# A change to a kernel

A Trainium2 kernel in raw Bass. Each change is traced through the code before it is run; then its result is given, and at the end why.

## The inputs

From the reference program:

~~~python
D_MODEL = 1024
BATCH = 1
SEQ = 512
DEPTH = 1
CHUNK = 64
LEFT_CHUNKS = 8
BAND = (LEFT_CHUNKS + 1) * CHUNK
ATT_HEADS = 8
ATT_HEAD_DIM = 64
ATT_WIDTH = ATT_HEADS * ATT_HEAD_DIM
MAX_REL = 128
LRU_WIDTH = D_MODEL
LRU_BLOCKS = 16
LRU_BLOCK = LRU_WIDTH // LRU_BLOCKS
CONV_WIDTH = 4
LRU_C = 8.0
D_FF = 2816
N_SUB = 3
EPS = 1e-6
PROJ_SIZES = (ATT_WIDTH, ATT_WIDTH, ATT_WIDTH, LRU_WIDTH, LRU_WIDTH, D_MODEL, D_MODEL)
PROJ_WIDTH = sum(PROJ_SIZES)
DEPTH_2 = 2
GRID_W = 64
CTX_LEN = 256
HEAD_DIM = 64
ROPE_FREQS = HEAD_DIM // 4
ROPE_THETA = 10000.0
Q_BLOCK = 128
ATTN_SCALE = HEAD_DIM ** -0.5
FOURIER_GROUP_DIM = 64
FOURIER_GROUPS = (3 * D_MODEL // 8) // FOURIER_GROUP_DIM
FOURIER_WIDTH = FOURIER_GROUPS * FOURIER_GROUP_DIM
DIFF_HEADS = D_MODEL // 256
DIFF_QK_WIDTH = DIFF_HEADS * 2 * HEAD_DIM
DIFF_V_DIM = 2 * HEAD_DIM
DIFF_V_WIDTH = DIFF_HEADS * DIFF_V_DIM
GQA_Q_HEADS = D_MODEL // 128
GQA_GROUP = 4
GQA_KV_HEADS = GQA_Q_HEADS // GQA_GROUP
N_MOD = 6
def setup_inputs(seed=0):
    out = dict(first_inputs(seed))
    for name, value in second_inputs(seed + 1).items():
        if name != "x":
            out[name + "_2"] = value
    return out
def setup_inputs(seed=0):
    import zlib
    import numpy as np
    out = dict(_drawn_inputs(seed))
    spreads = {}
    factors = {'norm_post': 3.062,
     'conv_b': 3.051,
     'lru_ba': 8.0,
     'lru_bx': 8.0,
     'b_mod_2': 2.752,
     'g_pre_mix_2': 7.346,
     'g_post_mix_2': 7.45,
     'g_pre_mlp_2': 6.726,
     'g_post_mlp_2': 7.8,
     'q_norm_2': 8.0,
     'k_norm_2': 8.0,
     'diff_lambda_2': 3.195,
     'diff_subln_2': 8.0,
     'conv_dw_bias_2': 8.0,
     'conv_ln_g_2': 8.0,
     'conv_ln_b_2': 25.245}
    for name, (base, spread) in spreads.items():
        noise = np.random.default_rng([zlib.crc32(name.encode()), seed]).standard_normal(out[name].shape)
        drawn = base * np.exp(spread * noise) if base else spread * noise
        out[name] = __import__('jax').numpy.asarray(drawn.astype(out[name].dtype))
    for name, factor in factors.items():
        out[name] = (out[name] * factor).astype(out[name].dtype)
    return out
~~~

## The kernel

This version passes the check below. Parts that the changes do not touch are left out, as marked.

~~~python
from contextlib import ExitStack, contextmanager
import math
import numpy as np
import concourse.bass as bass
from concourse import mybir
F32 = mybir.dt.float32
F32R = mybir.dt.float32r
BF16 = mybir.dt.bfloat16
ACT = mybir.ActivationFunctionType
ALU = mybir.AluOpType
AX = mybir.AxisListType
P = 128
# ... lines 13 to 54 left out
    up = [[up_gu(wgu, c, 0), up_gu(wgu, c, 1)] for c in range(n)]
# ... lines 56 to 78 left out
    ps = cols_panels(w, 0, 512) + cols_panels(w, 1664, 2176) + cols_panels(w, 512, 1024) + merge(4480, v["w_br_diff_2"][l])
# ... lines 80 to 110 left out
    def up(self, kind, key=None, by=1):
        s = self.sem(kind)
        self.count[kind] += by
        if key is not None:
            self.name(kind, key, kind, self.count[kind])
        return s, by
# ... lines 117 to 131 left out
        before = dict(self.count)
# ... lines 133 to 147 left out
class Mlp:
    def __init__(self, name, gated, T, first, mod0, mods):
# ... lines 150 to 153 left out
        self.O = 2 * T // P
# ... lines 155 to 208 left out
def program(nc, ctx, io, C, first, n_panels, stop):
    sem, up, at, known = C.sem, C.up, C.at, C.known
# ... lines 211 to 229 left out
    with arena as s:
        y_whole = sb("y", [KD * TT], F32, s)
        with ExitStack() as s2:
            tmp = sb("tmp", [2, TT], F32, s2)
            dhi = sb("dhi", [2, 2, TT], F32R, s2)
            dlo = sb("dlo", [2, 2, TT], F32R, s2)
# ... lines 236 to 290 left out
            with ExitStack() as s3:
                aq = sb("aq", [4, TT], F32, s3)
                with ExitStack() as s4:
                    pt2 = sb("pt2", [6, L], F32, s4)
                with ExitStack() as s4:
                    gate_d = sb("gate_d", [4, TT], F32, s4)
                with ExitStack() as s4:
                    vp = sb("vp", [3, TT + 90], F32, s4)
                with ExitStack() as s4:
                    fl = sb("fl", [2, TT], F32R, s4)
                    csq = sb("csq", [2, TT], F32, s4)
                    cvs = sb("cvs", [3, TT], F32, s4)
            with ExitStack() as s3:
                gate2 = sb("gate2", [4, TT], F32, s3)
            with ExitStack() as s3:
                uf = sb("uf", [2, TT], F32, s3)
                fh = sb("fh", [2, TT], F32R, s3)
        with ExitStack() as s2:
            sb("ch_in_use", [3, TT], F32, s2)
            lnr = sb("lnr", [TT], F32, s2)
            sb("cl_in_use", [3, TT], F32, s2)
            spare = sb("spare", [TT], F32, s2)
        with ExitStack() as s2:
            mh = sb("mh", [KD, TT], F32R, s2)
            ml = sb("ml", [KD, TT], F32R, s2)
        uf_tile = [uf[:, 0, :], uf[:, 1, :], spare[:, :]]
        csq_tile = [csq[:, 0, :], csq[:, 1, :], lnr[:, :]]
    ps = ctx.enter_context(nc.psum_tensor("ps", [P, 8, 512], F32))
    y = y_whole[:, :].rearrange("p (k t) -> p k t", t=TT)
    yt = y_whole[:, :].rearrange("p (t d) -> p t d", d=D)
    def const(name):
        return cst[:, CST[name]:CST[name] + dict(CST_SIZES)[name]]
    def pcol(name, j, n=1):
        return par[:, PAR[name] + j:PAR[name] + j + n]
    def spans(T):
        return [(0, L), (L, TT)][:1 if T <= L else 2]
    def wide(bank, T):
        return ps[:, bank:bank + len(spans(T)), :].rearrange("p a n -> p (a n)")[:, 0:T]
    def lin(a, b, i):
        return a if i is None else i * b + a
    raw_loaded = [sem("raw_loaded0"), sem("raw_loaded1")]
    mod_loaded = [sem("mod_loaded0"), sem("mod_loaded1")]
    hi_ready, lo_ready, panel_used = sem("hi_ready"), sem("lo_ready"), sem("panel_used")
    mod_read, mod_used = sem("mod_read"), sem("mod_used")
    first = {**{n: 10 ** 6 for n in ("mix1", "ffn2", "mix2", "mlp1", "mix3", "mlp2")}, **first}
    MLPS = {"ffn1": Mlp("ffn1", True, L, first["ffn1"], 8, ((2, 2), 3, 4)),
            "ffn2": Mlp("ffn2", True, L, first["ffn2"], 36, ((), 2, 5)),
            "mlp1": Mlp("mlp1", False, TT, first["mlp1"], 56, ((0,), 2, 7)),
            "mlp2": Mlp("mlp2", False, L, first["mlp2"], 84, ((), 0, 7))}
    LAYER, TOKENS = {"mix2": 0, "mix3": 1}, {"mix2": TT, "mix3": L}
    BRANCHES = ("d", "g", "f", "c")
    DFT_PANELS = [(0, 1, 2), (0, 1)]
    DV_BANK, GK_BANK = [4, 5, 6, 7, 4, 5], 2
    GV_BANK = {TT: 6, L: 0}
    GQ_BANK = {TT: [0, 2, 6, 0], L: [0, 1, 6, 7]}
    ROWS = lambda st, tag: Rows(tag, TOKENS[st])
    LAST_UNIT = {(st, tag): len(ROWS(st, tag).units) - 1 for st in LAYER for tag in "dg"}
    SCORE_ORDER, TURN_ORDER = (2, 0, 1, 3), (1, 3, 0, 2)
    head_bank = lambda u, w: (3 * (u % 2) + (1, 2, 1, 0)[w - 1], 3 * P if w == 1 else 0)
    piece = lambda T: L if T <= L else LC
    pieces = lambda ap, T: ap.rearrange("p (c w) -> p c w", w=piece(T))
    padded = lambda n, T: vp[:, n, 0:T + 30 * (T // piece(T))].rearrange("p (c w) -> p c w", w=piece(T) + 30)
    gate_tile = lambda tag: gate_d if tag == "d" else gate2
    HEAD_TAGS = [("gq", 0), ("gq", 1), ("gq", 2), ("gq", 3), ("gk", 0)]
    head_no = HEAD_TAGS.index
    HST = lambda tag: 12 * (head_no(tag) % 2)
    ROW_COL = lambda r, j: 68 + 8 * (r % 2) + j
    l0, l1 = 2 * NM1, 2 * (NM1 + NM2)
    NORMS = {
        "n0": (None, (L, 0, 8, ("norm_pre", 0))),
        "n1": ((L, 16, 0.5, ("norm_post", 0)), (L, 24, 32, ("norm_pre", 8))),
        "n2": ((L, 40, 1.0, ("norm_post", 8)), (L, 48, 56, ("norm_pre", 16))),
        "n3": ((L, 64, 0.5, ("norm_post", 16)), (TT, l0, l0 + 8, ("g_pre_mix", 0))),
        "n4": ((TT, l0 + 16, 1.0, ("g_post_mix", 0)), (TT, l0 + 24, l0 + 32, ("g_pre_mlp", 0))),
        "n5": ((TT, l0 + 40, 1.0, ("g_post_mlp", 0)), (TT, l1, l1 + 8, ("g_pre_mix", 8))),
        "n6": ((L, l1 + 16, 1.0, ("g_post_mix", 8)), (L, l1 + 24, l1 + 32, ("g_pre_mlp", 8))),
        "n7": ((L, l1 + 40, 1.0, ("g_post_mlp", 8)), None),
    }
    TILES = lambda T: range(T // P)
    OUT_BANK = lambda T, half, t: 4 * half + t if T <= L else (6 * half + t) % 8
    group_of = lambda t: 0 if t < L // P else 1
    JUNK_BANK = {"n0": 4, "n4": 4}
    COND_ROWS = {"ffn1": ("n0", 0, 1), "ffn2": ("n2", 1, 3), "mlp1": ("n4", 1, 3)}
    LAST_BANKS = [2, 6, 4, 0]
    FIRST_MODS = [mraw[:, 0, :], mraw[:, 1, :]] + [y_whole[:, PANEL * n:PANEL * (n + 1)] for n in range(3)] + [mod5[:, :], mraw[:, 0, :], mraw[:, 1, :]]
    TURN_BANKS = {L: [(7,), (6,), (5,), (4,)], TT: [(6, 7), (4, 5)]}
    turn_banks = lambda st: [(6,), (5,), (4,)] if st == "n0" else TURN_BANKS[NORMS[st][1][0]]
    def norm_order(st):
        post, pre = NORMS[st]
        early = [t for t in TILES(pre[0] if pre else 0) if post and t >= post[0] // P]
        out = []
        last = (post or pre)[0] // P
        for n in range(last + 1):
            if n < last:
                out.append(("post" if post else "pre", n))
            if post and pre and n >= 1:
                out.append(("pre", n - 1))
            if n < len(early):
                out.append(("pre", early[n]))
        return out
    MOD_NEED = {"n0": [(0, 16, 8)], "n1": [(16, 72, 36)], "n3": [(72, 112, 56)], "n5": [(112, 168, 84)]}
    GROUPS = [(0, L), (L, TT)]
    def hi_by_vector(T, k):
        return k % 2 == 1 if T <= L else k % 4 != 0
    def next_panel(norm):
        return first[NEXT[norm]]
    def groups(T):
        return [g for g in enumerate(GROUPS) if g[1][1] <= T]
    ORDER = ["n0", "ffn1", "n1", "mix1", "n2", "ffn2", "n3", "mix2", "n4", "mlp1", "n5", "mix3", "n6", "mlp2", "n7"][:stop]
    NEXT = {"n0": "ffn1", "n1": "mix1", "n2": "ffn2", "n3": "mix2", "n4": "mlp1", "n5": "mix3", "n6": "mlp2"}
    AFTER = dict(zip(ORDER, ORDER[1:]))
    block = ctx.enter_context(nc.Block())
    @block.sync
    def _(sp):
        sp.dma_start(par[:, :], io["par"]).then_inc(*up("par_in", "all", 16))
        sp.dma_start(raw[:, 0, :], io["panels"][0]).then_inc(raw_loaded[0], 16)
        sp.dma_start(cst[:, :], io["cst"]).then_inc(*up("cst_in", "all", 16))
        sp.dma_start(xin[:, :, :], io["xT"].rearrange("(k p) t -> p k t", p=P)).then_inc(*up("xT_in", "all", 16))
        for k in range(6, 8):
            sp.wait_ge(*at(("first_added0", "first_read1")[k - 6], "all"))
            sp.dma_start(FIRST_MODS[k], io["mod_panels"][k]).then_inc(*up(f"first_mod{k}", "in", 16))
        sp.dma_start(raw[:, 1, :], io["panels"][1]).then_inc(raw_loaded[1], 16)
        with sp.Fori(1, n_panels // 2) as i:
            for s in range(2):
                sp.wait_ge(lo_ready, i * 2 + (s - 1))
                sp.dma_start(raw[:, s, :], io["panels"][i * 2 + s]).then_inc(raw_loaded[s], 16)
        for t in TILES(L):
            sp.wait_ge(*at("out_kept", t))
            sp.dma_start(io["outT"].rearrange("(k p) t -> p k t", p=P)[:, :, t * P:(t + 1) * P], xout[:, t, :, :]).then_inc(sem("stored"), 16)
        sp.wait_ge(sem("stored"), 16 * 4)
    @block.gpsimd
    def _(pool):
        def in_quarters(s):
            for q in range(4):
                c = slice(q * PANEL // 4, (q + 1) * PANEL // 4)
                ins = pool.tensor_tensor(wlo[:, s, c], raw[:, s, c], whi[:, s, c].bitcast(F32), ALU.subtract)
            ins.then_inc(lo_ready, 1)
        def low_part(p):
            pool.wait_ge(hi_ready, p + 1)
            in_quarters(p % 2)
        def low_parts(a, b):
            if a % 2 and a < b:
                low_part(a)
                a += 1
            if a + 1 < b:
                with pool.Fori(a // 2, b // 2) as i:
                    for s in range(2):
                        pool.wait_ge(hi_ready, i * 2 + (s + 1))
                        in_quarters(s)
                a = b - b % 2
            if a < b:
                low_part(a)
        done = 0
        for st in [s for s in ORDER if s in NORMS and NORMS[s][0]]:
            upto = next_panel(st) + 1 if st in NEXT else n_panels
            low_parts(done, upto)
            done = upto
    @block.scalar
    def _(act):
        already_split = set()
        def split(p, i=None, by=0):
            if p >= n_panels or (i is None and p in already_split):
                return
            already_split.add(p)
            act.wait_ge(raw_loaded[p % 2], lin(16 * (p // 2 + 1), 8 * by, i))
            if p >= 2:
                act.wait_ge(panel_used, lin(p - 1, by, i))
# ... lines 458 to 495 left out
        def norm_tail(st):
            pre = NORMS[st][1]
            if pre:
# ... lines 499 to 501 left out
                for k in range(KD):
# ... lines 503 to 507 left out
                    for dst, kind in ((whole,) if hi_by_vector(T, k) else ((hhi[:, k, :], "h_hi"), whole)):
                        for g, (a, b) in groups(T):
                            act.activation(dst[:, a:b], ps[:, bank + g, 0:b - a], ACT.Identity,
                                           bias=mods[:, pre[1] + k, g:g + 1],
                                           scale=v[:, 2 + g, k:k + 1]).then_inc(*up(kind, (st, k, g)))
            else:
                for t in TILES(L):
                    act.wait_ge(*at("x_turned", t))
                    act.activation(xout[:, t, :, :].rearrange("p k n -> p (k n)"), ps[:, LAST_BANKS[t]:LAST_BANKS[t] + 2, :].rearrange("p a n -> p (a n)"),
                                   ACT.Copy).then_inc(*up("out_kept", t))
        def mlp(m):
# ... lines 519 to 521 left out
            def units(c, p, i=None, mods=(0, 0)):
                for n in range(2):
# ... lines 524 to 544 left out
                    act.activation(dhi[:, c % 2, n, 0:T], tmp[:, n, 0:T], ACT.Copy).then_inc(*up("hid_hi"))
# ... lines 546 to 705 left out
        def mix2(st):
# ... lines 707 to 713 left out
            def keep_hi(tag, nt, dst, src):
                for k in range(nt):
                    act.wait_ge(*at("ready", X(tag, k)))
                    act.activation(dst[:, k, 0:T], src(k), ACT.Copy).then_inc(*up("c_hi", X(tag, k)))
# ... lines 718 to 926 left out
    def _(dve):
# ... lines 928 to 945 left out
        def keep_mods(k, n, i=None, by=0):
# ... lines 947 to 949 left out
            dst = mods[:, 2 * k:2 * k + 2 * n, 0:conds] if i is None else mods[:, t, 0:conds]
            dve.tensor_copy(dst, mring[:, 0:2 * n, 0:conds]).then_inc(*up("mods_kept"))
        def first_mod(k):
            dve.wait_ge(*at(f"first_mod{k}", "in"))
            for j in range(KD):
# ... lines 955 to 957 left out
                else:
                    ins = dve.scalar_tensor_tensor(acc, w, s, acc, ALU.mult, ALU.add)
# ... lines 960 to 962 left out
        def prepare(st):
            post, pre = NORMS[st]
            v = vec[:, int(st[1]) % 2, :, :]
            for t0, t1, n in MOD_NEED.get(st, ()):
                name, b0 = ("b_ada", t0) if t0 < 72 else ("b_mod", t0 - 72)
                if st == "n0":
                    dve.wait_ge(mod_used, n)
                else:
                    dve.wait_ge(sem("mods_kept"), C.count["mods_kept"])
                for c in range(1 if t0 < 72 else 2):
                    src = ps[:, 7, 2 * t0 + c:2 * t1 + c:2] if st == "n0" else mods[:, t0:t1, c]
                    chain(dve.tensor_tensor(mods[:, t0:t1, c], src, pcol(name, b0, t1 - t0), ALU.add))
            if post:
                T, tg, factor, (gain, j) = post
                for g, _ in groups(T):
                    dve.scalar_tensor_tensor(v[:, g, :], mods[:, tg:tg + KD, g], factor,
                                             pcol(gain, j, KD), ALU.mult, ALU.mult).then_inc(*up("gate_col", (st, g)))
            if pre:
                T, _, tsc, (gain, j) = pre
                for g, _ in groups(T):
                    dve.scalar_tensor_tensor(v[:, 2 + g, :], mods[:, tsc:tsc + KD, g], 1.0,
                                             pcol(gain, j, KD), ALU.add, ALU.mult).then_inc(*up("scale_col", (st, g)))
        def norm_stats(st, finish=None):
            post, pre = NORMS[st]
            ready = 0
            order = norm_order(st)
            for what, t in order:
                if what == "post":
                    if finish:
                        while ready <= min(t + 1, post[0] // P - 1):
                            finish(ready)
                            ready += 1
                    if t == 0:
                        dve.wait_ge(*at("gate_rows", st))
                    dve.wait_ge(*at("ss", (st, "post", t)))
                    dve.tensor_tensor(yt[:, t, :], yt[:, t, :], grow[:, group_of(t), :], ALU.mult).then_inc(*up("gated_y", (st, t)))
                    dve.wait_ge(*at("root", (st, "post", t)))
                    chain(dve.reciprocal(stat[:, 0, t:t + 1], stat[:, 0, t:t + 1]))
                    dve.wait_ge(*at("gated_y", (st, t)))
                    dve.scalar_tensor_tensor(x[:, t, :], yt[:, t, :], stat[:, 0, t:t + 1], x[:, t, :], ALU.mult, ALU.add)\
                       .then_inc(*up("x_new", (st, t)))
                else:
                    dve.wait_ge(*at("root", (st, "pre", t)))
                    chain(dve.reciprocal(stat[:, 1, t:t + 1], stat[:, 1, t:t + 1]))
                    if post and t < post[0] // P:
                        dve.wait_ge(*at("x_new", (st, t)))
                    dve.tensor_scalar(yt[:, t, :], x[:, t, :], stat[:, 1, t:t + 1], None, ALU.mult).then_inc(*up("xn", (st, t)))
        def norm_low(st):
            pre = NORMS[st][1]
            if pre:
                T = pre[0]
                for k in range(KD):
                    dve.wait_ge(*at("hf", (st, k, groups(T)[-1][0])))
                    if hi_by_vector(T, k):
                        chain(dve.tensor_copy(hhi[:, k, 0:T], hf[:, k % 3, 0:T]))
                    dve.tensor_tensor(hlo[:, k, 0:T], hf[:, k % 3, 0:T],
                                      hhi[:, k, 0:T].bitcast(F32), ALU.subtract).then_inc(*up("h_lo", (st, k)))
        def mlp(m):
            st, T, O = m.name, m.T, m.O
            for kind in ("hid", "hid_lo", "added"):
                C.start(kind, st)
            for t in TILES(T):
                for half in range(2):
                    dve.memset(yt[:, t, half * 512:half * 512 + 512], 0.0).then_inc(*up("added"))
            def units(c, i=None, mods=(0, 0)):
                for n in range(2):
                    for v in (range(2, mods[1]) if n else range(min(2, mods[1]))):
                        mod(mods[0] + v, v, i, 2 * m.half)
                    e = lin(2 * c + n + 1, 4, i)
                    dve.wait_ge(*at("acted", ("start", st), e))
                    if m.gated:
                        dve.tensor_tensor(tmp[:, n, 0:T], tmp[:, n, 0:T], ps[:, 2 * n + 1, 0:T], ALU.mult)\
                           .then_inc(*up("hid"))
                    else:
                        dve.tensor_tensor(tmp[:, n, 0:T], tmp[:, n, 0:T], wide(2 * n, T), ALU.mult)\
                           .then_inc(*up("hid"))
                    dve.wait_ge(*at("hid_hi", ("start", st), e))
                    dve.tensor_tensor(dlo[:, c % 2, n, 0:T], tmp[:, n, 0:T],
                                      dhi[:, c % 2, n, 0:T].bitcast(F32), ALU.subtract).then_inc(*up("hid_lo"))
                if mods[1]:
                    keep_mods(mods[0], mods[1], i, 2 * m.half)
            def add(c, o, i=None):
                if o < O - 1:
                    dve.wait_ge(*at("down", ("start", st), lin((O - 1) * c + o + 1, 2 * (O - 1), i)))
                else:
# ... lines 1048 to 1054 stand in the diff
            for n in range(len(m.lead)):
                units(1 + n, mods=m.lead_mods(n))
                for o in range(O):
                    add(n, o)
            with C.loop(dve, m.trips) as i:
                for u in range(2):
                    units(m.loop0 + u, i, m.loop_mods(u))
                    for o in range(O):
                        add(m.loop0 + u - 1, o, i)
            for c in m.rest:
                units(c)
                for o in range(O):
                    add(c - 1, o)
            prepare(AFTER[st])
            def finish(t):
                add(m.C - 1, 2 * t)
                add(m.C - 1, 2 * t + 1)
                C.name("y", (AFTER[st], t), "added", C.count["added"])
            return finish
        dve.memset(ones[:, :], 1.0).then_inc(*up("ones", "all"))
        dve.memset(eps[:, :], EPS).then_inc(*up("eps", "all"))
        dve.wait_ge(*at("csil", "all"))
        for k in (0, 2, 4, 5, 6):
            first_mod(k)
        dve.wait_ge(*at("first_added2", "all"))
        dve.wait_ge(*at("first_read3", "all"))
        dve.wait_ge(*at("first_added4", "all"))
        norm_stats("n0")
        def softplus_of_minus_lambda():
            lam = pcol("lru_lambda", 0, KD)
            s8, neg, ab, e, s, s2, q = [small[:, KD * i:KD * (i + 1)] for i in range(7)]
            chain(dve.tensor_scalar(neg, lam, -1.0, None, ALU.mult))
            dve.tensor_tensor(ab, lam, neg, ALU.max).then_inc(*up("lam", "abs"))
            dve.wait_ge(*at("lam_exp", "all"))
            chain(dve.tensor_scalar(s, e, 2.0, None, ALU.add))
            chain(dve.reciprocal(s, s))
            chain(dve.tensor_tensor(s, s, e, ALU.mult))
            chain(dve.tensor_tensor(s2, s, s, ALU.mult))
            chain(dve.tensor_scalar(q, s2, 1.0 / 17, None, ALU.mult))
            for n in (15, 13, 11, 9, 7, 5, 3):
                chain(dve.scalar_tensor_tensor(q, q, 1.0 / n, s2, ALU.add, ALU.mult))
            chain(dve.scalar_tensor_tensor(q, q, 1.0, s, ALU.add, ALU.mult))
            chain(dve.tensor_scalar(neg, neg, 0.0, 8.0, ALU.max, ALU.mult))
            chain(dve.scalar_tensor_tensor(s8, q, 16.0, neg, ALU.mult, ALU.add))
        def mix1():
            softplus_of_minus_lambda()
            for n in range(2):
                dve.memset(xpad[:, n, 0:4], 0.0).then_inc(*up("xpad", n))
            for r in range(4):
                for n in range(2):
                    j = 2 * r + n
                    dve.wait_ge(*at("xcopy", (r, n)))
                    if r >= 1:
                        dve.wait_ge(*at("gates", (r - 1, n)))
                        dve.wait_ge(*at("gated_in", (r - 1, n)))
                    chain(dve.tensor_scalar(xc[:, n, :], xpad[:, n, 0:L], pcol("conv_w", j), pcol("conv_b", j),
                                            ALU.mult, ALU.add))
                    for t in range(1, 4):
                        ins = dve.scalar_tensor_tensor(xc[:, n, :], xpad[:, n, t:t + L], pcol("conv_w", KD * t + j),
                                                       xc[:, n, :], ALU.mult, ALU.add)
                        if t < 3:
                            chain(ins)
                    ins.then_inc(*up("xc", (r, n)))
                for n in range(2):
                    j = 2 * r + n
                    dve.wait_ge(*at("ga", (r, n)))
                    dve.tensor_scalar(ga[:, n, :], ga[:, n, :], small[:, j:j + 1], None, ALU.mult)\
                       .then_inc(*up("exponent", (r, n)))
                    dve.wait_ge(*at("gx", (r, n)))
                    dve.wait_ge(*at("xc", (r, n)))
                    dve.tensor_tensor(gx[:, n, :], gx[:, n, :], xc[:, n, :], ALU.mult).then_inc(*up("gated_in", (r, n)))
                for n in range(2):
                    dve.wait_ge(*at("decay", (r, n)))
                    chain(dve.tensor_tensor(hs[:, n, :], ga[:, n, :], ga[:, n, :], ALU.mult))
                    dve.scalar_tensor_tensor(gm[:, n, :], hs[:, n, :], 1.0, gm[:, n, :], ALU.add, ALU.mult)\
                       .then_inc(*up("one_less_a2", (r, n)))
                for n in range(2):
                    j = 2 * r + n
                    dve.wait_ge(*at("mult", (r, n)))
                    dve.wait_ge(*at("gated_in", (r, n)))
                    chain(dve.tensor_tensor(gm[:, n, :], gm[:, n, :], gx[:, n, :], ALU.mult))
                    chain(dve.tensor_tensor_scan(hs[:, n, :], ga[:, n, :], gm[:, n, :], 0.0, ALU.mult, ALU.add))
# ... lines 1137 to 1152 left out
            def biased_max(u):
                dve.wait_ge(*at(f"bias{u % 2}", u))
                chain(dve.memset(bias[0:64, u % 2, 192:256], float(np.finfo(np.float32).min)))
                for i in range(4):
# ... lines 1157 to 1162 left out
                    ins = dve.scalar_tensor_tensor(pr[:, u % 2, i, near:end], ps[:, b, c + near:c + end], SCALE,
                                                   bias[:, u % 2, 2 * P - (end - near):2 * P], ALU.mult, ALU.add)
                    if near:
                        chain(ins)
                        ins = dve.tensor_scalar(pr[:, u % 2, i, 0:near], ps[:, b, c:c + near], SCALE, pcol("rb_far", u),
                                                ALU.mult, ALU.add)
# ... lines 1169 to 1203 left out
            for j in range(2):
# ... lines 1205 to 1210 left out
                for t in range(4):
# ... lines 1212 to 1215 left out
                    dve.tensor_tensor(y[:, 4 * j + t, 0:L], y[:, 4 * j + t, 0:L], gate[:, t, :], ALU.add).then_inc(*up("merged", (j, "r", t)))
# ... lines 1217 to 1220 left out
        def mix2(st):
# ... lines 1222 to 1225 left out
            def turn(tag, t, src, dst, scratch, rope_event):
# ... lines 1227 to 1229 left out
                chain(dve.tensor_tensor(dst, src, rope[:, 0, :], ALU.mult))
                dve.tensor_tensor(dst, dst, scratch, ALU.add).then_inc(*up("roped", X(tag, t)))
# ... lines 1232 to 1235 left out
            def keep_lo(tag, nt, dst, hi, src):
                for k in range(nt):
                    dve.wait_ge(*at("c_hi", X(tag, k)))
                    dve.tensor_tensor(dst[:, k, 0:T], src(k), hi[:, k, 0:T].bitcast(F32), ALU.subtract)\
                       .then_inc(*up("c_lo", X(tag, k)))
            def merge(tag, j, p, between=None):
                for t in range(4):
# ... lines 1243 to 1250 left out
                    else:
                        dve.tensor_tensor(gate2[:, t, 0:T], wide(b, T), gate2[:, t, 0:T], ALU.mult).then_inc(*up("bank_read", X(tag, j, t)))
                        dve.wait_ge(*at("bank_read", X(tag, j, t)))
                        dve.tensor_tensor(y[:, k, 0:T], y[:, k, 0:T], gate2[:, t, 0:T], ALU.add).then_inc(*up("gated", X(tag, j, t)))
# ... lines 1255 to 1275 left out
            def row_probs(rows, r):
# ... lines 1277 to 1281 left out
                if len(js) == 2:
                    chain(dve.tensor_scalar(pr2[:, r % 2, 1, 0:n], pr2[:, r % 2, 1, 0:n], small[:, c + 1:c + 2],
                                            small[:, 48:49], ALU.mult, ALU.mult))
                    dve.scalar_tensor_tensor(pr2[:, r % 2, 0, 0:n], pr2[:, r % 2, 0, 0:n], small[:, c:c + 1],
                                             pr2[:, r % 2, 1, 0:n], ALU.mult, ALU.add).then_inc(*up("probs", X(rows.tag, r)))
# ... lines 1287 to 1310 left out
            dve.tensor_reduce(small[:, 50:52], v[:, :, 0, :], AX.X, ALU.add).then_inc(*up("lv_sums", st))
            dve.wait_ge(*at("lv_exp", st))
            chain(dve.tensor_tensor(small[:, 48:49], small[:, 53:54], small[:, 52:53], ALU.subtract))
            chain(dve.tensor_scalar(small[:, 48:49], small[:, 48:49], -lam_init, None, ALU.add))
# ... lines 1315 to 1336 left out
            def normed(tag, size, bank, gain, dst):
                dve.wait_ge(*at("hkept", X(tag)))
                dve.scalar_tensor_tensor(dst, wide(bank, size), gain, rstd[:, 0:size], ALU.mult, ALU.mult).then_inc(*up("hnormed", X(tag)))
# ... lines 1340 to 1364 left out
            def tap(i):
                n, t = i // 31, i % 31
                dve.wait_ge(*at(*(("vp", X(n)) if t == 0 else ("tap", X(i - 1)))))
                src, dst = padded(n, T)[:, :, t:t + w], pieces(cvs[:, n, 0:T], T)
                f = pcol("conv_dw", 93 * l + 3 * t + n)
                if t == 0:
                    ins = dve.tensor_scalar(dst, src, f, pcol("conv_dw_b", 3 * l + n), ALU.mult, ALU.add)
                else:
                    ins = dve.scalar_tensor_tensor(dst, src, f, dst, ALU.mult, ALU.add)
# ... lines 1374 to 1410 left out
            for n in range(3):
                dve.wait_ge(*at("conv", X(n)))
                dve.wait_ge(*at("mean_sum", X(2)))
                dve.scalar_tensor_tensor(cvs[:, n, 0:T], wide(4, T), -1.0 / 384, cvs[:, n, 0:T], ALU.mult, ALU.add)\
                   .then_inc(*up("centred", X(n)))
            dve.wait_ge(*at("var_sum", X(2)))
            dve.tensor_scalar(lnr[:, 0:T], wide(6, T), 1.0 / 384, EPS, ALU.mult, ALU.add).then_inc(*up("cvar", X()))
# ... lines 1418 to 1451 left out
    def _(pe):
        def tri(out, a, b, first, last):
            pe.matmul(out, a[0], b[0], start=first, stop=False)
            pe.matmul(out, a[0], b[1], start=False, stop=False)
            return pe.matmul(out, a[1], b[0], start=False, stop=last)
# ... lines 1457 to 1488 left out
                pe.wait_ge(*at("y", (st, NORMS[st][0][0] // P - 1)))
            for t in TILES(T):
                if k == 0:
                    pe.wait_ge(*at("xn", (st, t)))
                c = bank * 512 + t * P
                ins = pe.transpose(ps[:, c // 512, c % 512:c % 512 + P], yt[:, t, k * P:(k + 1) * P], const("ident"))
            ins.then_inc(*up("turned", (st, k)))
        def gate_rows(st, banks, reader=None):
            for g, _ in groups(NORMS[st][0][0]):
                pe.wait_ge(*at("gate_col", (st, g)))
                if reader:
                    claim(banks[2 * g:2 * g + 2], ("gate_row", (st, g)))
                for k in range(KD):
                    col = vec[:, int(st[1]) % 2, g, k:k + 1].to_broadcast([P, P])
                    ins = pe.matmul(ps[:, banks[2 * g + k // 4], (k % 4) * P:(k % 4 + 1) * P], col, const("ident"), start=True, stop=True)
                ins.then_inc(*up("gate_sums", (st, g)))
        def norm(st):
            post, pre = NORMS[st]
            if pre:
                for k in range(len(turn_banks(st))):
                    turn_h(st, k)
            else:
                for t in TILES(L):
                    pe.wait_ge(*at("x_new", (st, t)))
                    pe.wait_ge(*at("y", (st, min(t + 1, 3))))
                    for k in range(KD):
                        ins = pe.transpose(ps[:, LAST_BANKS[t] + k // 4, (k % 4) * P:(k % 4 + 1) * P], x[:, t, k * P:(k + 1) * P], const("ident"))
                    ins.then_inc(*up("x_turned", t))
        def turn_more(st, k):
            turn_h(st, k + len(turn_banks(st)))
        def mlp(m):
            st, T, H, O = m.name, m.T, m.H, m.O
            for kind in ("up_first", "down"):
                C.start(kind, st)
            pre = ORDER[ORDER.index(st) - 1]
            def up_operands(p, n, h, k):
                mv = slice(*spans(T)[0 if m.gated else h])
                return (ps[:, 2 * n + h, 0:mv.stop - mv.start],
                        wtile(p + n if m.gated else p, KD, CW, k, h * P if m.gated else n * P),
                        (hhi[:, k, mv], hlo[:, k, mv]))
            def up_product(p, n, h, k):
                return tri(*up_operands(p, n, h, k), k == 0, k == KD - 1)
            def first_ups():
                pe.wait_ge(hi_ready, m.p0 + 1)
                for k in range(KD):
                    pe.wait_ge(*at("h_lo", (pre, k)))
                    for n in range(1 if m.gated else 2):
                        for h in range(2 if m.gated else H):
                            by_high(*up_operands(m.p0, n, h, k), k == 0)
                    turn_more(pre, k)
                pe.wait_ge(lo_ready, m.p0 + 1)
                for n in range(1 if m.gated else 2):
                    for h in range(2 if m.gated else H):
                        for k in range(KD):
                            ins = by_low(*up_operands(m.p0, n, h, k), k == KD - 1)
                    if m.gated or n == 1:
                        ins.then_inc(panel_used, 1)
                    else:
                        ins.then_inc(*up("up_first"))
                if m.gated:
                    pe.wait_ge(lo_ready, m.p0 + 2)
                    for h in range(2):
                        for k in range(KD):
                            ins = up_product(m.p0, 1, h, k)
                    ins.then_inc(panel_used, 1)
            def ups(c, p, i=None):
                for n in range(2):
                    pn = p + n if m.gated else p
                    if m.gated or n == 0:
                        pe.wait_ge(lo_ready, lin(pn + 1, m.per_trip, i))
                    pe.wait_ge(*at("hid", ("start", st), lin(2 * (c - 1) + n + 1, 4, i)))
                    for h in range(2 if m.gated else H):
                        for k in range(KD):
                            ins = up_product(p, n, h, k)
                    if m.gated or n == 1:
                        ins.then_inc(panel_used, 1)
                    else:
                        ins.then_inc(*up("up_first"))
            def down(c, p, i=None):
                pe.wait_ge(lo_ready, lin(p + 1, m.per_trip, i))
# ... lines 1569 to 1578 stand in the diff
                    if c == m.C - 1 and o == 1:
                        gate_rows(AFTER[st], (0, 1, 2, 3))
                ins.then_inc(panel_used, 1)
            first_ups()
            for n in range(len(m.lead)):
                ups(1 + n, m.panel(1 + n))
                down(n, m.panel(1 + n) + m.UP)
            with C.loop(pe, m.trips) as i:
                for u in range(2):
                    c = m.loop0 + u
                    ups(c, m.panel(c), i)
                    down(c - 1, m.panel(c) + m.UP, i)
            for c in m.rest:
                ups(c, m.panel(c))
                down(c - 1, m.panel(c) + m.UP)
            down(m.C - 1, m.p0 + (m.UP + 1) * m.C - 1)
        free = {}
        def claim(banks, event):
            for b in banks:
                if b in free:
                    pe.wait_ge(*at(*free[b]))
                free[b] = event
        def ended(ins, p, n, last):
            if last:
                ins.then_inc(panel_used, 1)
                C.name("out", (p, n), "panel_used", p + 1)
            else:
                ins.then_inc(*up("out", (p, n)))
        def project(p, kt, cw, src, T, banks, events, ready=None, whole=True, more=None, amid=None):
            if ready and len(set(banks)) == len(banks):
                pe.wait_ge(hi_ready, p + 1)
                for n, bank in enumerate(banks):
                    claim(range(bank, bank + len(spans(T))), events[n])
                for k in range(kt):
                    pe.wait_ge(*at(*ready(k)))
                    for n, bank in enumerate(banks):
                        for h, (a, b) in enumerate(spans(T)):
                            by_high(ps[:, bank + h, 0:b - a], wtile(p, kt, cw, k, n * P), src(k, a, b), k == 0)
                    if more:
                        more(k)
                pe.wait_ge(lo_ready, p + 1)
                for n, bank in enumerate(banks):
                    for h, (a, b) in enumerate(spans(T)):
                        for k in range(kt):
                            ins = by_low(ps[:, bank + h, 0:b - a], wtile(p, kt, cw, k, n * P), src(k, a, b), k == kt - 1)
                    ended(ins, p, n, whole and n == len(banks) - 1)
                return
            pe.wait_ge(lo_ready, p + 1)
            for n in range(cw // P):
                if n >= len(banks):
                    break
                claim(range(banks[n], banks[n] + len(spans(T))), events[n])
                for h, (a, b) in enumerate(spans(T)):
                    for k in range(kt):
                        if ready and n == 0 and h == 0:
                            pe.wait_ge(*at(*ready(k)))
                        hi, lo = src(k, a, b)
                        ins = tri(ps[:, banks[n] + h, 0:b - a], wtile(p, kt, cw, k, n * P), (hi, lo), k == 0, k == kt - 1)
                        if amid and 2 * (k + 1) == kt:
                            amid(n, h)
                    if h == len(spans(T)) - 1:
                        ended(ins, p, n, whole and n == len(banks) - 1)
                    if more:
                        more(n, h)
        def by_token(p, cw, c0, c1, T, banks, events, n0=0, more=None):
            pe.wait_ge(lo_ready, p + 1)
            for t in range(T // P):
                claim([banks[t]], events[t])
                for k in range(KD):
                    a = (hhi[:, k, t * P:(t + 1) * P], hlo[:, k, t * P:(t + 1) * P])
                    b = wtile(p, KD, cw, k, c0, c1 - c0)
                    ins = tri(ps[:, banks[t], 0:c1 - c0], a, b, k == 0, k == KD - 1)
                ended(ins, p, n0 + t, t == T // P - 1)
                if more:
                    more(t)
        def from_h(k, a, b):
            return hhi[:, k, a:b], hlo[:, k, a:b]
        def out_product(st, T, p, src, ready):
            gate_rows(st, (6, 7, 6, 7), reader=True)
            for half in range(2):
                for rows in range(2):
                    q = p + 2 * half + rows
                    pe.wait_ge(lo_ready, q + 1)
                    for t in TILES(T):
# ... lines 1663 to 1665 left out
                        for k in range(4):
# ... lines 1667 to 1669 left out
                            ins = tri(ps[:, bank, :], src(kk, t * P, (t + 1) * P), wtile(q, 4, 512, k, 0, 512), kk == 0, kk == KD - 1)
# ... lines 1671 to 1762 left out
        def mix2(st):
# ... lines 1764 to 1921 left out
            for g, (a, b) in groups(T):
                t0, t1, n = a // P, b // P, b - a
                over_group(t0)
                for t in range(t0, t1):
# ... lines 1926 to 1930 left out
                    for f in range(3):
                        if t == t0:
                            claim([4 + f], ("yf_lo", X(g, f)))
                        for part in range(2):
                            c = f * CW + part * P
                            ins = tri(ps[:, 4 + f, 0:n], (fh[:, t % 2, c:c + P], fl[:, t % 2, c:c + P]),
# ... lines 1937 to 1999 left out
    ps = []
# ... lines 2001 to 2065 left out
~~~

## The check

Each version is built for the chip and then run in the instruction-level simulator with its race detector on. The run must end, and the outputs must be finite and agree with the reference within bounds. A version can fail by a data race, a semaphore race, a deadlock, NaN or inf, wrong values, a read of memory that it has not written, or a refusal by the build. The simulator fills memory that was never written with NaN and refuses most reads of bytes that still belong to an earlier tile.

## Change 1, to the kernel above

~~~diff
--- before.py
+++ after.py
@@ -1048,7 +1048,7 @@
                     dve.wait_ge(panel_used, lin(down_panel(m, c) + 1, m.per_trip, i))
                 dve.wait_ge(*at("added", ("start", st), lin(O * c + o + 1, 2 * O, i)))
                 dst = yt[:, o // 2, (o % 2) * 512:(o % 2) * 512 + 512]
-                dve.tensor_tensor(dst, ps[:, 4 + o % 3, :], dst, ALU.add).then_inc(*up("added"))
+                dve.tensor_tensor(dst, ps[:, 4 + o % 4, :], dst, ALU.add).then_inc(*up("added"))
             units(0)
             if st in COND_ROWS:
                 dve.wait_ge(*at("cond_rows", st))
@@ -1569,10 +1569,10 @@
                 pe.wait_ge(*at("hid_lo", ("start", st), lin(2 * c + 2, 4, i)))
                 for o in range(O):
                     tok, half = slice(o // 2 * P, (o // 2 + 1) * P), o % 2
-                    prior = O * (c + 1) + o - 3 if o >= 3 else O * c + max(q for q in range(O) if q % 3 == o)
+                    prior = O * (c + 1) + o - 4 if o >= 4 else O * c + max(q for q in range(O) if q % 4 == o)
                     pe.wait_ge(*at("added", ("start", st), lin(prior + 1, 2 * O, i)))
                     for k in range(2):
-                        ins = tri(ps[:, 4 + o % 3, :], (dhi[:, c % 2, k, tok], dlo[:, c % 2, k, tok]),
+                        ins = tri(ps[:, 4 + o % 4, :], (dhi[:, c % 2, k, tok], dlo[:, c % 2, k, tok]),
                                   wtile(p, 2, D, k, half * 512, 512), k == 0, k == 1)
                     if o < O - 1:
                         ins.then_inc(*up("down"))
~~~

### Trace

1. The diff, in order.
   - DVE `add`: the PSUM operand moves from `4 + o % 3` (banks 4-6) to `4 + o % 4` (banks 4-7). `dst` and the `added` increment are unchanged.
   - PE `down`, `prior`: distance 3 becomes 4, and the residue class becomes `q % 4`. This feeds the `added` wait.
   - PE `down`, `tri`: the output bank moves to `4 + o % 4`. Bank 7 is new to the `down` products.

2. Does the new `prior` name the last reader of the bank? With T=512, O=8. The eight memsets bring `added` to 8, and add (c,o) brings it to 8(c+1)+o+1.
   - c=0, o=0: `max(q)`=4, so the wait is for 5, which the memsets meet.
   - c=0, o=4: prior=8, wait 9, which is add (0,0), the earlier reader of bank 4.
   - c=1, o=3: prior=8+7=15, wait 16, which is add (0,7), the reader of bank 7.
   - Last chunk, o=7: prior=8(c+1)+3, which is add (c,3), bank 7 again.

   The loop step `2 * O` covers two chunks. The PE/DVE ring is guarded.

3. `mlp1` runs over TT, with O = 2*TT/128 divisible by 4 for TT=768. For o=0, `max(q)`=8, which is add (c-1,8), bank 4. For o=11, prior is add (c,7), bank 7. This agrees too.

4. Can the waits close into a cycle? PE may now be four products ahead. The DVE add waits for `down` of its own product, and of the adds PE waits only for one four products back. No cycle arises from the numbers.

5. Is each operand legal? `ps` is `[P, 8, 512]` F32, so bank 7 exists, and 512 fp32 fill exactly one bank. Each group opens with `k == 0` as start, and the Trainium skill's PSUM page says that clears the accumulation bits over the bank and quadrants written, so stale bank 7 bits do no harm.

6. Who else holds bank 7 at the start of an MLP? The n0 mods: `src = ps[:, 7, 2 * t0 + c:2 * t1 + c:2] if st == "n0"`. These are read in `prepare`, and `scale_col`, ACT's `hf` and `h_lo` stand between that read and the first `down`. For n2 and n6, `TURN_BANKS[L]` begins with bank 7. ACT reads the turned bank, then `h_lo` for every k is awaited in `first_ups`. Both uses, and n4's turns through banks 6 and 7 in `TURN_BANKS[TT]`, end before the first product into bank 7.

7. Who holds bank 7 at the end? The last chunk overlaps the next norm: `finish(ready)` runs the adds one tile ahead inside `norm_stats`, and `C.name("y", (AFTER[st], t), ...)` releases each tile as soon as its two halves are added. The consumer announcing `ss (st, "post", t)` is not DVE, and its lines are left out.
   - The table `JUNK_BANK = {"n0": 4, "n4": 4}` shows that the norms keep a PSUM bank for throwaway output, with n0 and n4 as listed exceptions. The other norms therefore take some default bank.
   - For n1, n3, n5 and n7, `gate_rows(AFTER[st], (0, 1, 2, 3))` is issued inside the last `down` at o==1, so banks 0 and 1, and at n5 banks 0-3, may be live. Banks 4-6 belonged to `down` in the passing code. Bank 7 is the one left over.
   - At n0 bank 7 holds mods, and n4 follows `mix2`, whose `gate_rows` uses 6 and 7.

8. What would happen at n1 if the default is 7? After adds o=0,1, `y` for t=0 is released and the square-sum writer may write bank 7. PE meanwhile writes o=3 there, waiting only for the preceding chunk's add o=7, and later o=7, waiting only for add o=3. DVE reads bank 7 for o=3 after `down`. None of these waits names `ss`, so nothing printed orders the writer for t=0 against these PE and DVE accesses. The Trainium skill states that two engines on one bank and quadrant at once collide.

9. Does the bank 7 transpose of the next norm matter? `turn_h` waits for `y` of the last post tile before its pre transposes, so the adds out of bank 7 have ended. That closes it.

10. Weighing: the ring arithmetic is exact, and the start of each MLP is ordered. The open exposure is the last chunk's bank 7 against the next norm's scratch writes, whose default bank stands in unprinted lines but is narrowed to 7 by the printed table and bank assignments. The forecast is an unordered access pair on PSUM bank 7, met first at the end of `ffn1`; wrong sums would follow only after that.

Verdict before the run: it fails with a data race (chance of passing: 23 in 100).

### Result

The version failed with a data race.

~~~text
PsumBankConflict: PSUM bank conflict (core 0): PE WRITE(ps) and the earlier DVE READ(ps) both use PSUM bank 6, partitions 0-31, and nothing orders them: the earlier instruction is DVE instruction #2678 and engine PE is only synchronized with DVE instructions through #2677.
Prior Instruction I-8553 : DVE TensorTensor wait:S[sm_added]>=523 out=[dt.float32@b_y_set+3072:[[6144, 128], [1, 512]]] in=[dt.float32@ps_set+3072:[[4096, 128], [1, 512]], dt.float32@b_y_set+3072:[[6144, 128], [1, 512]]] op=AluOpType.add  update:S[sm_added]++1
Current Instruction I-23016 :  PE Matmult wait:S[sm_added]>=530 out=[dt.float32@ps_set+3072:[[4096, 128], [1, 128]]] in=[dt.float32@b_cst_set:[[512, 128], [1, 128]], dt.float32@b_x_set+1024:[[6144, 128], [1, 128]]] start_tensor_calc=True stop_tensor_calc=True is_transpose=True tile_size=(128, 128) tile_position=(0, 0) 
~~~

## Trying a fix

The current instruction is a PE transpose in `n7`: output offset 3072 is bank 6, and input offset 1024 is `x[:, 1, :]`, so t=1 with `LAST_BANKS[1]` = 6, covering banks 6 and 7. The prior read is the last chunk's DVE add whose y offset 3072 is tile 3, half 0, so o=6. PE waits for `added` 530, which is `y` of tile 2, after o=5; add o=6 brings 531 and o=7 brings 532. Under `o % 3` the last reader of bank 6 was o=5, so `min(t + 1, 3)` sufficed. The change to `o % 4` gives bank 6 to o=6 and bank 7 to o=7. A repair must make t=1 wait for `y` of tile 3. Later tiles already do. Reordering `LAST_BANKS` would move scratch overlaps that rest on left-out lines. The printed `turn_h` wait already names the last post tile.

~~~diff
--- before.py
+++ after.py
@@ -1511,5 +1511,5 @@
                 for t in TILES(L):
                     pe.wait_ge(*at("x_new", (st, t)))
-                    pe.wait_ge(*at("y", (st, min(t + 1, 3))))
+                    pe.wait_ge(*at("y", (st, min(2 * t + 1, 3))))
                     for k in range(KD):
                         ins = pe.transpose(ps[:, LAST_BANKS[t] + k // 4, (k % 4) * P:(k % 4 + 1) * P], x[:, t, k * P:(k + 1) * P], const("ident"))
~~~

The waits now name `y` tiles 1, 3, 3, 3, so t=1 follows adds o=6 and o=7, the last readers of banks 6 and 7. No cycle arises: DVE reaches `finish(3)` before post tile 2, and it needs only products PE issued earlier. No count or space changes. The remaining risk is another conflict later in `n7` in left-out lines. The earlier MLP ends show no reported conflict, which weighs against a fault over scratch in bank 7. Chance of passing: 90 in 100.

The patched version passed the check.

The message names bank 6 and add o=6; by the same bank formula tile 1 also needs add o=7, which reads bank 7. The passing run shows that waiting for both is enough for the simulator; the patched version was not run on a chip. The patch cures the fault and keeps the ring of four; it gives up the overlap of those adds with tile 1's transpose. "A repair must make t=1 wait" is too strong: in `LAST_BANKS`, banks 4 and 5 for tile 1 would fit `y` 2. The objection about scratch overlaps guesses at left-out lines.

## Why change 1 failed

The deciding rule is in the code: the `y` wait before a transpose must cover the last reader of each bank it takes. With the ring of three, the last add out of bank 6 was o=5, which `y` of tile 2 covers, and bank 7 lay outside the adds. With the ring of four, the last adds out of banks 6 and 7 are o=6 and o=7, which only `y` of tile 3 covers. The PSUM page says simultaneous PE and DVE use of one bank and quadrant is an error, and an early transpose would overwrite product o=6. A chip could raise that error or give wrong sums.

The trace in hindsight. The forecast of a data race was right, but it rested on a wrong cause: steps 7 and 8 blamed a norm's scratch writer on bank 7, at `n1`, resting on left-out lines and a guessed default of `JUNK_BANK`.

Step 10 is false in the bank, the other party and the place that it forecasts. The reported pair is an add of the last chunk of `mlp2` and a transpose of `n7`, on bank 6.

The patched version keeps the new ring and leaves `JUNK_BANK` unchanged, so step 8's suspected conflict does not show in the simulator.

Step 9 checked only `turn_h`. The branch without `pre`, with `LAST_BANKS`, was printed and not examined, so its "That closes it" is false for `n7`. The ring counts of steps 2 and 3 recompute correctly.

To carry over. When a ring of PSUM banks is lengthened, recompute which index last reads each bank and test every later user of those banks whose wait covers only some of the indices, as the `y` wait before `LAST_BANKS` does here.
